# Ordering of the GpSimd relative-bias table setup in the layer A attention phase against the input phase's normalisation

A Trainium2 kernel in raw Bass, reviewed for correctness before it was run.

## The reference

~~~python
import math
import jax
import jax.numpy as jnp
from jax import lax
import numpy as np
D_MODEL = 1024
BATCH = 1
SEQ = 1024
DEPTH = 2
DEC_BATCH = 8
DEC_SEQ = 4
PAST_LEN = 512
PAGE_SIZE = 128
HEAD_DIM = 128
N_MIXERS = 2
DIL_GROUPS = ((128, 1), (512, 4), (2048, 16))
N_GROUPS = len(DIL_GROUPS)
HEADS_PER_GROUP = 4
N_HEADS_A = N_GROUPS * HEADS_PER_GROUP
WIDTH_A_QKV = N_HEADS_A * HEAD_DIM
WIDTH_A_OUT = HEADS_PER_GROUP * HEAD_DIM
N_MEM = 256
MEM_HEADS = 4
WIDTH_MEM = MEM_HEADS * HEAD_DIM
N_HEADS_B = 8
WIDTH_B = N_HEADS_B * HEAD_DIM
CONV_W = 4
CHUNK = 64
BRANCH_A = WIDTH_A_OUT + WIDTH_MEM
BRANCH_B = WIDTH_B + WIDTH_MEM
IN_A = 3 * WIDTH_A_QKV + WIDTH_MEM + BRANCH_A
IN_B = 3 * WIDTH_B + 2 * N_HEADS_B + WIDTH_MEM + BRANCH_B
N_LAYERS_A = (DEPTH + 1) // 2
N_LAYERS_B = DEPTH // 2
N_BUCKETS = 32
MAX_EXACT = N_BUCKETS // 2
MAX_DIST = 2048
EPS = 1e-6
NEG = -1e30
SCALE = HEAD_DIM ** -0.5
kernel_name = 'dilated_swa_gated_delta_hybrid_step'
def rmsnorm(x, w):
    xf = x.astype(jnp.float32)
    y = xf * lax.rsqrt(jnp.mean(xf * xf, axis=-1, keepdims=True) + EPS)
    return (y * w.astype(jnp.float32)).astype(x.dtype)
def l2norm(x):
    return x * lax.rsqrt(jnp.sum(x * x, axis=-1, keepdims=True) + EPS)
def rel_bucket(dist):
    df = jnp.maximum(dist, 1).astype(jnp.float32)
    large = MAX_EXACT + (jnp.log(df / MAX_EXACT) / math.log(MAX_DIST / MAX_EXACT)
                         * (N_BUCKETS - MAX_EXACT)).astype(jnp.int32)
    return jnp.where(dist < MAX_EXACT, dist, jnp.minimum(large, N_BUCKETS - 1))
def mem_attend(q, mk, mv):
    s = jnp.einsum('bthe,bmhe->bhtm', q, mk).astype(jnp.float32) * SCALE
    p = jax.nn.softmax(s, axis=-1).astype(mv.dtype)
    return jnp.einsum('bhtm,bmhe->bthe', p, mv)
def dilated_group_prompt(q, k, v, dil, win, bias_tab):
    B, T, H, hd = q.shape
    nb = win // dil
    span = nb * dil
    Tp = -(-T // span) * span
    nblk = Tp // span
    pad = ((0, 0), (0, Tp - T), (0, 0), (0, 0))
    qb, kb, vb = [jnp.pad(a, pad).reshape(B, nblk, nb, dil, H, hd) for a in (q, k, v)]
    def with_prev(a):
        prev = jnp.pad(a, ((0, 0), (1, 0), (0, 0), (0, 0), (0, 0), (0, 0)))[:, :-1]
        return jnp.concatenate([prev, a], axis=2)
    kk, vv = with_prev(kb), with_prev(vb)
    i = jnp.arange(nb)[:, None]
    j = jnp.arange(2 * nb)[None, :]
    dsub = i + nb - j
    band = (dsub >= 0) & (dsub <= nb)
    blk = jnp.arange(nblk)[:, None, None]
    valid = band[None] & ((blk * nb + j[None] - nb) >= 0)
    bias = bias_tab[rel_bucket(jnp.maximum(dsub, 0) * dil)].astype(jnp.float32)
    s = jnp.einsum('bnirhe,bnjrhe->bnrhij', qb, kk).astype(jnp.float32) * SCALE
    s = s + bias.transpose(2, 0, 1)
    s = jnp.where(valid[None, :, None, None], s, NEG)
    lse = jax.nn.logsumexp(s, axis=-1)
    p = jnp.exp(s - lse[..., None]).astype(v.dtype)
    o = jnp.einsum('bnrhij,bnjrhe->bnirhe', p, vv).reshape(B, Tp, H, hd)[:, :T]
    lse = lse.transpose(0, 1, 4, 2, 3).reshape(B, Tp, H)[:, :T]
    return o, lse
def dilated_group_sample(q, k, v, kbuf, vbuf, dil, win, bias_tab):
    B, T, H, hd = q.shape
    L = kbuf.shape[1]
    kc = jnp.concatenate([kbuf, k], axis=1)
    vc = jnp.concatenate([vbuf, v], axis=1)
    nk = win // dil + 1
    jd = jnp.arange(nk) * dil
    pos = PAST_LEN + jnp.arange(T)[:, None] - jd[None]
    idx = pos - (PAST_LEN - L)
    valid = (pos >= 0) & (idx >= 0)
    idx = jnp.clip(idx, 0, L + T - 1)
    kg = kc[:, idx]
    vg = vc[:, idx]
    bias = bias_tab[rel_bucket(jd)].astype(jnp.float32)
    s = jnp.einsum('bthe,btjhe->bthj', q, kg).astype(jnp.float32) * SCALE + bias.T
    s = jnp.where(valid[None, :, None, :], s, NEG)
    lse = jax.nn.logsumexp(s, axis=-1)
    p = jnp.exp(s - lse[..., None]).astype(v.dtype)
    o = jnp.einsum('bthj,btjhe->bthe', p, vg)
    keep = min(win, L + T)
    return o, lse, kc[:, L + T - keep:], vc[:, L + T - keep:]
def layer_a(h, mem_k, mem_v, w_in, w_out, rel_bias, bufs):
    B, T, _ = h.shape
    proj = h @ w_in
    q, k, v, qm, z = jnp.split(proj, [WIDTH_A_QKV, 2 * WIDTH_A_QKV, 3 * WIDTH_A_QKV,
                                      3 * WIDTH_A_QKV + WIDTH_MEM], axis=-1)
    q, k, v = [a.reshape(B, T, N_GROUPS, HEADS_PER_GROUP, HEAD_DIM) for a in (q, k, v)]
    outs, lses, new_bufs = [], [], []
    for g, (win, dil) in enumerate(DIL_GROUPS):
        bias_g = rel_bias[:, g * HEADS_PER_GROUP:(g + 1) * HEADS_PER_GROUP]
        if bufs is None:
            o, l = dilated_group_prompt(q[:, :, g], k[:, :, g], v[:, :, g], dil, win, bias_g)
            keep = min(win, T)
            nkb, nvb = k[:, T - keep:, g], v[:, T - keep:, g]
        else:
            o, l, nkb, nvb = dilated_group_sample(q[:, :, g], k[:, :, g], v[:, :, g],
                                                  bufs[2 * g], bufs[2 * g + 1], dil, win, bias_g)
        outs.append(o)
        lses.append(l)
        new_bufs.extend([nkb, nvb])
    alpha = jax.nn.softmax(jnp.stack(lses, axis=0), axis=0)
    o = jnp.einsum('gbth,gbthe->bthe', alpha.astype(h.dtype), jnp.stack(outs, axis=0))
    om = mem_attend(qm.reshape(B, T, MEM_HEADS, HEAD_DIM), mem_k, mem_v)
    branch = jnp.concatenate([o.reshape(B, T, WIDTH_A_OUT), om.reshape(B, T, WIDTH_MEM)], axis=-1)
    return (branch * jax.nn.silu(z)) @ w_out, new_bufs
def to_chunks(a, C, N):
    B, T = a.shape[:2]
    a = jnp.pad(a, [(0, 0), (0, N * C - T)] + [(0, 0)] * (a.ndim - 2))
    a = a.reshape((B, N, C) + a.shape[2:])
    return a.transpose((1, 0, 3, 2) + tuple(range(4, a.ndim)))
def gated_delta(q, k, v, g, beta, S0):
    B, T, H, dk = q.shape
    dv = v.shape[-1]
    C = min(CHUNK, T)
    N = -(-T // C)
    qc, kc, vc = to_chunks(q, C, N), to_chunks(k, C, N), to_chunks(v, C, N)
    gc = jnp.cumsum(to_chunks(g, C, N), axis=-1)
    bc = to_chunks(beta, C, N)
    tri = jnp.tril(jnp.ones((C, C), dtype=bool))
    strict = jnp.tril(jnp.ones((C, C), dtype=bool), -1)
    diff = gc[..., :, None] - gc[..., None, :]
    decay = jnp.where(tri, jnp.exp(jnp.where(tri, diff, 0.0)), 0.0)
    kb = kc * bc[..., None]
    lmat = jnp.where(strict, jnp.einsum('nbhik,nbhjk->nbhij', kb, kc) * decay, 0.0)
    rhs = jnp.concatenate([vc * bc[..., None], kb * jnp.exp(gc)[..., None]], axis=-1)
    sol = lax.linalg.triangular_solve(lmat, rhs, left_side=True, lower=True, unit_diagonal=True)
    u, w = sol[..., :dv], sol[..., dv:]
    aqk = jnp.einsum('nbhik,nbhjk->nbhij', qc, kc) * decay
    qg = qc * jnp.exp(gc)[..., None]
    g_last = gc[..., -1]
    kdec = kc * jnp.exp(g_last[..., None] - gc)[..., None]
    def step(S, xs):
        u_i, w_i, aqk_i, qg_i, kdec_i, gl_i = xs
        v_new = u_i - jnp.einsum('bhck,bhkv->bhcv', w_i, S)
        o_i = jnp.einsum('bhck,bhkv->bhcv', qg_i, S) + jnp.einsum('bhij,bhjv->bhiv', aqk_i, v_new)
        S = S * jnp.exp(gl_i)[..., None, None] + jnp.einsum('bhck,bhcv->bhkv', kdec_i, v_new)
        return S, o_i
    S, o = lax.scan(step, S0, (u, w, aqk, qg, kdec, g_last))
    o = o.transpose(1, 0, 3, 2, 4).reshape(B, N * C, H, dv)[:, :T]
    return o, S
def layer_b(h, mem_k, mem_v, w_in, conv_w, a_log, dt_bias, o_norm_w, w_out, conv_state, delta_state):
    B, T, _ = h.shape
    proj = h @ w_in
    qkv, b, a, qm, z = jnp.split(proj, [3 * WIDTH_B, 3 * WIDTH_B + N_HEADS_B,
                                        3 * WIDTH_B + 2 * N_HEADS_B,
                                        3 * WIDTH_B + 2 * N_HEADS_B + WIDTH_MEM], axis=-1)
    if conv_state is None:
        prefix = jnp.zeros((B, CONV_W - 1, 3 * WIDTH_B), qkv.dtype)
    else:
        prefix = conv_state.astype(qkv.dtype)
    xpad = jnp.concatenate([prefix, qkv], axis=1)
    conv = xpad[:, 0:T] * conv_w[0]
    for wi in range(1, CONV_W):
        conv = conv + xpad[:, wi:wi + T] * conv_w[wi]
    new_conv = xpad[:, T:]
    conv = jax.nn.silu(conv).astype(jnp.float32)
    q, k, v = [c.reshape(B, T, N_HEADS_B, HEAD_DIM) for c in jnp.split(conv, 3, axis=-1)]
    q = l2norm(q) * SCALE
    k = l2norm(k)
    beta = jax.nn.sigmoid(b.astype(jnp.float32))
    g = -jnp.exp(a_log.astype(jnp.float32)) * jax.nn.softplus(a.astype(jnp.float32)
                                                              + dt_bias.astype(jnp.float32))
    if delta_state is None:
        S0 = jnp.zeros((B, N_HEADS_B, HEAD_DIM, HEAD_DIM), jnp.float32)
        sdt = h.dtype
    else:
        S0 = delta_state.astype(jnp.float32)
        sdt = delta_state.dtype
    o, S = gated_delta(q, k, v, g, beta, S0)
    o = rmsnorm(o, o_norm_w).astype(h.dtype).reshape(B, T, WIDTH_B)
    om = mem_attend(qm.reshape(B, T, MEM_HEADS, HEAD_DIM), mem_k, mem_v).reshape(B, T, WIDTH_MEM)
    branch = jnp.concatenate([o, om], axis=-1) * jax.nn.silu(z)
    return branch @ w_out, new_conv, S.astype(sdt)
def setup_inputs(seed: int = 0) -> dict:
    key = jax.random.key(seed)
    ks = iter(jax.random.split(key, 32))
    def nrm(shape, scale):
        return jax.random.normal(next(ks), shape, jnp.float32) * scale
    def win(g):
        return (N_LAYERS_A, DEC_BATCH, min(DIL_GROUPS[g][0], PAST_LEN), HEADS_PER_GROUP, HEAD_DIM)
    mem_shape = (DEPTH, DEC_BATCH, N_MEM, MEM_HEADS, HEAD_DIM)
    dt = jnp.exp(jax.random.uniform(next(ks), (N_LAYERS_B, N_HEADS_B), jnp.float32,
                                    math.log(1e-3), math.log(1e-1)))
    return {
        'x_prompt': nrm((BATCH, SEQ, D_MODEL), 1.0),
        'x_sample': nrm((DEC_BATCH, DEC_SEQ, D_MODEL), 1.0),
        'cache_win_k0': nrm(win(0), 1.0),
        'cache_win_v0': nrm(win(0), 1.0),
        'cache_win_k1': nrm(win(1), 1.0),
        'cache_win_v1': nrm(win(1), 1.0),
        'cache_win_k2': nrm(win(2), 1.0),
        'cache_win_v2': nrm(win(2), 1.0),
        'state_conv': nrm((N_LAYERS_B, DEC_BATCH, CONV_W - 1, 3 * WIDTH_B), 1.0),
        'state_delta': nrm((N_LAYERS_B, DEC_BATCH, N_HEADS_B, HEAD_DIM, HEAD_DIM), 0.1),
        'cache_mem_k': nrm(mem_shape, 1.0),
        'cache_mem_v': nrm(mem_shape, 1.0),
        'mem_prompt': nrm((BATCH, N_MEM, D_MODEL), 1.0),
        'norm_w': 1.0 + nrm((DEPTH, D_MODEL), 0.02),
        'final_norm_w': 1.0 + nrm((D_MODEL,), 0.02),
        'rel_bias': nrm((N_BUCKETS, N_HEADS_A), 0.5),
        'w_in_a': nrm((N_LAYERS_A, D_MODEL, IN_A), D_MODEL ** -0.5),
        'w_out_a': nrm((N_LAYERS_A, BRANCH_A, D_MODEL), BRANCH_A ** -0.5),
        'w_in_b': nrm((N_LAYERS_B, D_MODEL, IN_B), D_MODEL ** -0.5),
        'conv_w': nrm((N_LAYERS_B, CONV_W, 3 * WIDTH_B), CONV_W ** -0.5),
        'a_log': jnp.log(jax.random.uniform(next(ks), (N_LAYERS_B, N_HEADS_B), jnp.float32, 1.0, 16.0)),
        'dt_bias': jnp.log(jnp.expm1(dt)),
        'o_norm_w': 1.0 + nrm((N_LAYERS_B, HEAD_DIM), 0.02),
        'w_out_b': nrm((N_LAYERS_B, BRANCH_B, D_MODEL), BRANCH_B ** -0.5),
        'w_mem_kv': nrm((DEPTH, D_MODEL, 2 * WIDTH_MEM), D_MODEL ** -0.5),
    }
def reference(x_prompt, x_sample, cache_win_k0, cache_win_v0, cache_win_k1, cache_win_v1,
              cache_win_k2, cache_win_v2, state_conv, state_delta, cache_mem_k, cache_mem_v,
              mem_prompt, norm_w, final_norm_w, rel_bias, w_in_a, w_out_a, w_in_b, conv_w,
              a_log, dt_bias, o_norm_w, w_out_b, w_mem_kv):
    xp, xs = x_prompt, x_sample
    Bp = x_prompt.shape[0]
    p_win = [[] for _ in range(2 * N_GROUPS)]
    s_win = [[] for _ in range(2 * N_GROUPS)]
    p_conv, p_delta, s_conv, s_delta, p_mk, p_mv = [], [], [], [], [], []
    for i in range(DEPTH):
        li = i // N_MIXERS
        hp = rmsnorm(xp, norm_w[i])
        hs = rmsnorm(xs, norm_w[i])
        mkv = jnp.einsum('bmd,de->bme', mem_prompt, w_mem_kv[i])
        mk_p = mkv[..., :WIDTH_MEM].reshape(Bp, N_MEM, MEM_HEADS, HEAD_DIM)
        mv_p = mkv[..., WIDTH_MEM:].reshape(Bp, N_MEM, MEM_HEADS, HEAD_DIM)
        p_mk.append(mk_p)
        p_mv.append(mv_p)
        if i % N_MIXERS == 0:
            yp, bp = layer_a(hp, mk_p, mv_p, w_in_a[li], w_out_a[li], rel_bias, None)
            ys, bs = layer_a(hs, cache_mem_k[i], cache_mem_v[i], w_in_a[li], w_out_a[li], rel_bias,
                             (cache_win_k0[li], cache_win_v0[li], cache_win_k1[li],
                              cache_win_v1[li], cache_win_k2[li], cache_win_v2[li]))
            for n in range(2 * N_GROUPS):
                p_win[n].append(bp[n])
                s_win[n].append(bs[n])
        else:
            yp, cp, dp = layer_b(hp, mk_p, mv_p, w_in_b[li], conv_w[li], a_log[li], dt_bias[li],
                                 o_norm_w[li], w_out_b[li], None, None)
            ys, cs, ds = layer_b(hs, cache_mem_k[i], cache_mem_v[i], w_in_b[li], conv_w[li],
                                 a_log[li], dt_bias[li], o_norm_w[li], w_out_b[li],
                                 state_conv[li], state_delta[li])
            p_conv.append(cp)
            p_delta.append(dp)
            s_conv.append(cs)
            s_delta.append(ds)
        xp = xp + yp
        xs = xs + ys
    y_prompt = rmsnorm(xp, final_norm_w)
    y_sample = rmsnorm(xs, final_norm_w)
    return (y_prompt, y_sample,
            jnp.stack(p_win[0]), jnp.stack(p_win[1]), jnp.stack(p_win[2]),
            jnp.stack(p_win[3]), jnp.stack(p_win[4]), jnp.stack(p_win[5]),
            jnp.stack(p_conv), jnp.stack(p_delta), jnp.stack(p_mk), jnp.stack(p_mv),
            jnp.stack(s_win[0]), jnp.stack(s_win[1]), jnp.stack(s_win[2]),
            jnp.stack(s_win[3]), jnp.stack(s_win[4]), jnp.stack(s_win[5]),
            jnp.stack(s_conv), jnp.stack(s_delta))
_drawn_inputs = setup_inputs
def setup_inputs(seed=0):
    import zlib
    import numpy as np
    out = dict(_drawn_inputs(seed))
    spreads = {}
    factors = {}
    for name, (base, spread) in spreads.items():
        noise = np.random.default_rng([zlib.crc32(name.encode()), seed]).standard_normal(out[name].shape)
        drawn = base * np.exp(spread * noise) if base else spread * noise
        out[name] = jnp.asarray(drawn.astype(out[name].dtype))
    for name, factor in factors.items():
        out[name] = (out[name] * factor).astype(out[name].dtype)
    return out
~~~

## The kernel before

This version failed with a data race:

~~~text
RaceCondition: Single-core race (core 0)
WRITE(arena) without proper synchronization with prior op READ(arena) which is DVE instruction #43, but this WRITE is only synchronized with DVE instructions through #41.
Prior Instruction I-507 : DVE TensorScalarPtr wait:S[in_dve]>=9 out=[dt.float32@arena_set+41794:[[52900, 32], [1, 1024]]] in=[dt.float32@arena_set+41794:[[52900, 32], [1, 1024]], dt.float32@arena_set+33576:[[52900, 32], [1, 1]], dt.float32@arena_set+44866:[[52900, 32], [1, 1024]]] op0=AluOpType.mult reverse0=False op1=AluOpType.mult reverse1=False apply_transpose=False is_tensor_scalar_addr=False is_scalar_tensor_tensor=True is_tensor_tensor_scan=False negate_second_output=False  update:S[in_normed]++1
Current Instruction I-6099 :  PL Memset out=[dt.float32@arena_set+45570:[[52900, 128], [1, 512]]] mode=Const constant=4048155338  update:S[b2_set]++1
~~~

Parts that the change does not touch are left out, as marked.

~~~python
import math
from contextlib import ExitStack
import numpy as np
import concourse.bass as bass
from concourse import mybir
from concourse.alu_op_type import AluOpType as ALU
F32 = mybir.dt.float32
ACT = mybir.ActivationFunctionType
AX = mybir.AxisListType.X
P = 128
D = 1024
KD = D // P
SEQ = 1024
NT = SEQ // P
NB, DT = 8, 4
NS = NB * DT
TOK = SEQ + NS
E = 128
H = 4
GROUPS = ((128, 1), (512, 4), (2048, 16))
PAST = 512
QKV_A = 3 * H * E
HB = 8
WB = HB * E
NMEM = 256
CW = 4
NBUCKET = 32
EPS = 1e-6
NEG = -1e30
SCALE = E ** -0.5
OW = E + 2
PART = TOK // 3
TAIL = SEQ - 2 * PART
RING = 4
LEVELS = 7
# ... lines 36 to 84 left out
NMATS = M_HSEL + 1
# ... lines 86 to 88 left out
class Chain:
    def __init__(self, nc, eng, name):
        self.eng, self.sem, self.n = eng, nc.alloc_semaphore(name), 0
# ... lines 92 to 95 left out
class Ring:
    def __init__(self, nc, tile, block_of):
        self.slots, self.block_of, self.begun = tile, block_of, 0
        self.loaded = [nc.alloc_semaphore(f"weights_loaded{i}") for i in range(RING)]
        self.used = nc.alloc_semaphore("weights_used")
# ... lines 101 to 108 left out
def build(nc, ins, outs):
# ... lines 110 to 114 left out
    dram = lambda name, shape: nc.dram_tensor(name, shape, F32, kind="Internal").ap()
# ... lines 116 to 121 left out
    sb = nc.alloc_sbuf_tensor("arena", [P, size], F32)
# ... lines 123 to 139 left out
    NMB = 8
    B0 = NMB
    NSTAGE = 4 * H
    BM = B0 + 3 * NSTAGE
# ... lines 144 to 156 left out
    M_BLOCKS = [(0, 0), (0, 1), (0, 2), (0, 3), (1, 0), (1, 1), (1, 2), (2, 0), (2, 1), (1, 3), (3, 0), (3, 1),
                (2, 2), (2, 3), (3, 2), (3, 3)]
    M_AT = {x: n for n, x in enumerate(M_BLOCKS)}
# ... lines 160 to 183 left out
    bank = [nc.alloc_psum_tensor(f"bank{i}", [P, 512], F32) for i in range(8)]
    copies = nc.alloc_semaphore("copies")
    stored = {n: nc.alloc_semaphore(f"stored_{n}") for n in (
        "mem", "kv", "new_rows", "x1", "state", "conv", "sample_states0", "sample_states1", "y0", "y1")}
    gate_in = nc.alloc_semaphore("gate_inputs")
    w_out_in = [nc.alloc_semaphore(f"w_out_in{l}") for l in range(2)]
    w_out_late = nc.alloc_semaphore("w_out_late")
    phase_sems = []
    def sem(name):
        phase_sems.append(nc.alloc_semaphore(name))
# ... lines 194 to 215 left out
    WO_EARLY = (0, 1, 2, 7)
    const_in, tab_in, mats_in = (nc.alloc_semaphore(n) for n in ("const_in", "tab_in", "mats_in"))
    NTAB = 3 + H
# ... lines 219 to 222 left out
    NCOPY = 6 * NB // 2
# ... lines 224 to 227 left out
    XT = NT + 1
    TILES = [XT, XT + 1] + list(range(XT))
# ... lines 230 to 244 left out
    FRONT = [("tile", XT), ("tile", XT + 1), ("block", 0), ("block", 1), ("tile", 0), ("tile", 1), ("block", 2),
# ... lines 246 to 248 left out
    x_in = [sem(f"in_x_loaded{n}") for n in range(NT + 3)]
    (eps_set, id_in, w_in, sq, root, normed, tr, ev_a, ev_v, mem_ev, mem_tr, mem_tev, rel_in, rel_set, tab_mm) = (
        sem(f"in_{n}") for n in ("eps_set", "ident", "w_in", "sq", "root", "normed", "tr", "ev_a", "ev_v", "mem_read",
                                 "mem_turned", "mem_turned_read", "rel_in", "rel_set", "table_mm"))
    tab_row, tab_out = nc.alloc_semaphore("table_row"), nc.alloc_semaphore("table_out")
    tab_copied, b2_set = nc.alloc_semaphore("table_copied"), nc.alloc_semaphore("b2_set")
# ... lines 255 to 313 left out
    def _(pe):
# ... lines 315 to 322 left out
        def tile(n):
            r, x = rows_in(n), TILES.index(n)
            if n < XT:
                pe.wait_ge(normed, n + 1)
            else:
                pe.wait_ge(x_in[n], 16)
# ... lines 329 to 392 left out
    def _(dve):
        own = Chain(nc, dve, "in_dve")
        def norm(n):
# ... lines 396 to 400 left out
            nc.vector.scalar_tensor_tensor(out=xs[0:r, n], in0=xs[0:r, n], scalar=stat[0:r, 32 + n:33 + n],
                                           in1=wb[0:r], op0=ALU.mult, op1=ALU.mult).then_inc(normed, 1)
        def mem_turned(b):
            dve.wait_ge(mem_tr, b + 1)
# ... lines 405 to 441 left out
    PIECES = [(0, 0), (0, 1), (1, 0), (1, 1), (2, 0), (2, 1), (0, 2), (1, 2), (2, 2)]
    EARLY, NEARLY = 5, 3
    A_TILES = list(range(NT - 1)) + [NT, NT - 1]
# ... lines 445 to 447 left out
    NC, NPRE = 11, 16
    BEGIN = 20
    SETS = ((win_sources(ck0, ck1, ck2), win_sources(cv0, cv1, cv2), 3), (mem_sources(cmk, 0), mem_sources(cmv, 0), 2))
    tiles = [[(b, c) for g in range(nset) for b in range(NB) for c in range(len(kc_)) if kc_[c][1] == g]
             for kc_, _, nset in SETS]
    NTL = [len(t) for t in tiles]
# ... lines 454 to 473 left out
    ldp = [nc.alloc_semaphore(f"cache_ready{n}") for n in range(NPRE)]
# ... lines 475 to 502 left out
    Z = [[Z_small[0], Z_wide, Z_small[1]], [Z_mem[:, 0:NB, :], Z_mem[:, NB:2 * NB, :]]]
# ... lines 504 to 510 left out
    ENT = (14, 14, 16, 12)
    EBASE = (0, 14, 28, 44, 56)
# ... lines 513 to 528 left out
    PARTS = [(j, k) for j in range(1, 9) for k in range(KD)]
    TURNS = (6, 6, 8, 0)
    FIRST = [max(n - 2, 0) for n in TURNS]
# ... lines 532 to 690 left out
                    beside(s, PARTS[t + 2:t + 3])
                    turn(e + 4 + t, [(c, permuted(qkv[:, s % 2, 1], g, us[c])) for c in range(2)])
            for u in range(8):
                scores(s, u)
                if u:
                    turn_probs(s, u - 1)
                beside(s, parts_beside(g, u))
                if s == NSTAGE - 1:
                    mem_block(u)
                if u:
                    values(s, u - 1)
                if u and s == NSTAGE - 1:
                    mem_turn(u - 1)
            turn_probs(s, 7)
            if s + 2 < NSTAGE:
                piece(s + 2, 0, range(KD - 4 if g == 3 else KD))
            if s == NSTAGE - 1:
                mem_turn(7)
            values(s, 7)
            if g == 3:
                pe.wait_ge(comb_o, h + 1)
                for t in range(4):
                    turn(EBASE[3] + 56 * h + 8 + t, [(c, ocomb[:, 2 * t + c, :]) for c in range(2)])
                    if s + 2 < NSTAGE:
                        piece(s + 2, 0, (KD - 4 + t,))
                    else:
                        first_out_unit(t)
    @block.scalar
    def _(act):
        def piece(s, j):
            i, part_ = j // 3, j % 3
            b, h, g = 3 * s + i, s // 4, s % 4
            if j == 0:
                after(act, o_read, 8 * (s - 1))
                if g == 1:
                    after(act, t_read, EBASE[4] * h)
            f = ACT.Silu if g == 3 and i else ACT.Copy
            if part_ < 2:
                act.wait_ge(pj_done, 2 * b + part_ + 1)
            else:
                act.wait_ge(ring.used, B0 + b + 1)
            n = PART if part_ < 2 else TAIL
            src, dst = bank[part_][:, 0:n], qkv[:, s % 2, i, part_ * PART:part_ * PART + n]
            if g in (1, 2):
                dil = GROUPS[g][1]
                src = src.rearrange("e (i r) -> e i r", r=dil)
                dst = qkv[:, s % 2, i, 0:SEQ].rearrange("e (r i) -> e i r", r=dil)[:, part_ * PART // dil:
                                                                                      (part_ * PART + n) // dil]
            m = nc.scalar.activation(dst, src, f)
            if part_ == 2:
                if g < 3:
                    dst = (qs, ks, vs)[i][:, g, h * NS:(h + 1) * NS]
                else:
                    dst = (qms[:, h * NS:(h + 1) * NS], zs[:, h, :], zs[:, H + h, :])[i]
                m = nc.scalar.activation(dst, bank[2][:, TAIL:PART], f)
            m.then_inc(pj_read, 1)
        def exps(s, u):
            g, x = s % 4, unit(s, u)
            c = 0 if wide(g, u) else P
            act.wait_ge(mx_done, x + 1)
            if g == 3:
                nm, l = stat[:, u:u + 1], stat[:, 8 + u:9 + u]
                after(act, p_norm, 8 * (s // 4) + u - 7)
            else:
                o = ow if g else og[0]
                nm, l = o[:, u, E:E + 1], o[:, u, E + 1:E + 2]
            nc.scalar.activation(pr[:, x % 2, c:256], sS[:, x % 2, c:256], ACT.Exp, bias=nm,
                                 accum_out=l).then_inc(p_done, 1)
        for j in range(9):
            piece(0, j)
        for s in range(NSTAGE):
            more = s + 1 < NSTAGE
            if more:
                piece(s + 1, 0)
            for u in range(8):
                if unit(s, u) >= 2:
                    act.wait_ge(pv_done, unit(s, u) - 1)
                exps(s, u)
                if s % 4 == 3 and u == 4:
                    act.wait_ge(comb_w, s // 4 * 2 + 1)
                    nc.scalar.activation(wcomb[:, 1, :], wcomb[:, 0, :], ACT.Exp).then_inc(comb_e, 1)
                if more:
                    for j in ended_beside(s % 4, u):
                        piece(s + 1, j)
                else:
                    act.wait_ge(ring.used, BM + u + 1)
                    if u >= 4:
                        after(act, m1_tr, u - 1)
                    nc.scalar.copy(mkT[:, H + u, :] if u < 4 else vT_m[:, u % 2], bank[u % 2][:, 0:NMEM]
                                   ).then_inc(m1_ev, 1)
    @block.vector
    def _(dve):
        own = Chain(nc, dve, "dve_a")
        def turned(e, dst, w=256, lo=0):
            dve.wait_ge(t_done, e + 1)
            nc.vector.tensor_copy(dst, tB[e % 2][:, lo:lo + w]).then_inc(t_read, 1)
        def top(s, u):
            g, x, h = s % 4, unit(s, u), s // 4
            c = 0 if wide(g, u) else P
            dve.wait_ge(sc_done, x + 1)
            after(dve, p_done, x - 1)
            if g == 3:
                i = nc.vector.tensor_scalar(sS[:, x % 2, :], sB[x % 2][:, 0:256], SCALE, None, ALU.mult)
            else:
                bias = b2[:, h, :] if g == 2 else b01[:, g * H + h, c:256]
                i = nc.vector.scalar_tensor_tensor(out=sS[:, x % 2, c:256], in0=sB[x % 2][:, c:256], scalar=SCALE,
                                                   in1=bias, op0=ALU.mult, op1=ALU.add)
            i.then_inc(sc_read, 1)
            dve.wait_ge(sc_read, x + 1)
            nm = stat[:, u:u + 1] if g == 3 else (ow if g else og[0])[:, u, E:E + 1]
            nc.vector.reduce_max(nm, sS[:, x % 2, c:256], axis=AX, negate=True).then_inc(mx_done, 1)
        def normed(s, u):
            g, x, h = s % 4, unit(s, u), s // 4
            if g == 3:
                dve.wait_ge(p_done, x + 1)
                own(nc.vector.reciprocal(stat[:, 16 + u:17 + u], stat[:, 8 + u:9 + u]))
                nc.vector.tensor_scalar(pr[:, x % 2, :], pr[:, x % 2, :], stat[:, 16 + u:17 + u], None,
                                        ALU.mult).then_inc(p_norm, 1)
        def probs_turned(s, u):
            g, x, h = s % 4, unit(s, u), s // 4
            e = EBASE[g] + 56 * h + ENT[g] - (8 if g < 3 else 12) + u
            c = 0 if wide(g, u) else P
            turned(e, pT[:, x % 2, c:256], 256 - c, c)
        def outputs(s, u):
            g, x, h = s % 4, unit(s, u), s // 4
            dve.wait_ge(pv_done, x + 1)
            if g == 3:
                i = nc.vector.tensor_tensor(brT[:, H + h, u * P:(u + 1) * P], oB[:, 0:P],
                                            qkv[:, s % 2, 2, u * P:(u + 1) * P], ALU.mult)
            else:
                i = nc.vector.tensor_copy((ow if g else og[0])[:, u, 0:E], oB[:, 0:P])
            i.then_inc(o_read, 1)
        def weights(h):
            dve.wait_ge(og_in, 16 * 2 * (h + 1))
            nm = [og[g][:, :, E] for g in range(3)]
            l = [og[g][:, :, E + 1] for g in range(3)]
            e = [wcomb[:, 1, g * NT:(g + 1) * NT] for g in range(3)]
            m, r = wcomb[:, 3, 0:NT], wcomb[:, 3, NT:2 * NT]
            own(nc.vector.tensor_tensor(m, nm[0], nm[1], ALU.min))
            own(nc.vector.tensor_tensor(m, m, nm[2], ALU.min))
            for g in range(3):
                i = nc.vector.tensor_tensor(wcomb[:, 0, g * NT:(g + 1) * NT], m, nm[g], ALU.subtract)
            i.then_inc(comb_w, 1)
            dve.wait_ge(comb_e, h + 1)
            for g in range(3):
                own(nc.vector.tensor_tensor(wcomb[:, 2, g * NT:(g + 1) * NT], e[g], l[g], ALU.mult))
            own(nc.vector.tensor_tensor(r, wcomb[:, 2, 0:NT], wcomb[:, 2, NT:2 * NT], ALU.add))
            own(nc.vector.tensor_tensor(r, r, wcomb[:, 2, 2 * NT:3 * NT], ALU.add))
            own(nc.vector.reciprocal(m, r))
            for g in range(3):
                i = nc.vector.tensor_tensor(wcomb[:, 2, g * NT:(g + 1) * NT], e[g], m, ALU.mult)
            i.then_inc(comb_w, 1)
        def mem_turned(b):
            dve.wait_ge(m1_tr, b + 1)
            dst = (mk_tok if b < 4 else mv)[:, 2:4, (b % 4) * E:(b % 4 + 1) * E]
            nc.vector.tensor_copy(dst, bank[2][:, 0:NMEM].rearrange("p (c e) -> p c e", e=E)).then_inc(m1_tev, 1)
        for s in range(NSTAGE):
            h, g = s // 4, s % 4
            e = EBASE[g] + 56 * h
            if g < 3:
                after(dve, kv_out, 16 * (8 * h + (0, 2, 4)[g]))
                for t in range(4):
                    turned(e + t, vtok[:, 2 * t:2 * t + 2, :])
                for t, u in enumerate(((6, 4) if g == 0 else (4, 6) if g == 1 else (0, 2, 4, 6))):
                    turned(e + 4 + t, ktok[:, u:u + 2, :])
            if g == 2:
                dve.wait_ge(og_out, 16 * (4 * h + 2))
            if g == 1:
                after(dve, og_out, 16 * 4 * h)
            if s == 0:
                dve.wait_ge(tab_in, 16 * NTAB)
            if s == 1:
                dve.wait_ge(mats_in, 16)
                for t in range(3):
                    own(nc.vector.tensor_tensor(bias_s[:, 2 * t + 1, :], bias_s[:, 2 * t + 1, :], mat(M_SBLK),
                                                ALU.add))
            for u in range(8):
                top(s, u)
                if u:
                    probs_turned(s, u - 1)
                normed(s, u)
                if u:
                    outputs(s, u - 1)
                if u and s == NSTAGE - 1:
                    mem_turned(u - 1)
                if g == 3 and u == 4:
                    weights(h)
            probs_turned(s, 7)
            if s == NSTAGE - 1:
                mem_turned(7)
            outputs(s, 7)
            if g == 3:
                for t in range(4):
                    e = EBASE[3] + 56 * h + 8 + t
                    dve.wait_ge(t_done, e + 1)
                    nc.vector.tensor_tensor(brT[:, h, t * 256:(t + 1) * 256], tB[e % 2][:, 0:256],
                                            qkv[:, s % 2, 1, t * 256:(t + 1) * 256], ALU.mult).then_inc(t_read, 1)
    @block.gpsimd
    def _(pool):
        own = Chain(nc, pool, "pool_a")
        tables_in(pool)
        for h in range(H):
            copy_cache(pool, *((ck1, sk1, 512, DT), (cv1, sv1, 512, DT), (ck2, sk2, 512, 0),
                               (cv2, sv2, 512, 0))[h])
            if h == H - 1:
                pool.wait_ge(sc_read, 8 * (NSTAGE - 1))
                for v in Z_small:
                    own(nc.gpsimd.memset(v, 0.0))
                for g in (0, 2):
                    own(nc.gpsimd.tensor_copy(spread(0, g), gathered(0, g, q_of[0](g))))
            pool.wait_ge(comb_w, 2 * h + 2)
            after(pool, t_read, EBASE[4] * h)
            w = lambda g: wcomb[:, 2, g * NT:(g + 1) * NT].unsqueeze(2).to_broadcast([P, NT, E])
            own(nc.gpsimd.tensor_tensor(ocomb[:, :, :], og[0][:, :, 0:E], w(0), ALU.mult))
            own(nc.gpsimd.tensor_tensor(og[1][:, :, 0:E], og[1][:, :, 0:E], w(1), ALU.mult))
            own(nc.gpsimd.tensor_tensor(og[2][:, :, 0:E], og[2][:, :, 0:E], w(2), ALU.mult))
            own(nc.gpsimd.tensor_tensor(ocomb[:, :, :], ocomb[:, :, :], og[1][:, :, 0:E], ALU.add))
            nc.gpsimd.tensor_tensor(ocomb[:, :, :], ocomb[:, :, :], og[2][:, :, 0:E], ALU.add).then_inc(comb_o, 1)
        pool.wait_ge(comb_o, H)
        nc.gpsimd.memset(Z_wide, 0.0)
    SMAX, SNORM = {("key", 1, 1): 0, ("val", 0, 1): 1}, {("key", 1, 5): 0, ("val", 0, 5): 1}
    SEXP = {("key", 1, 3): 0, ("val", 0, 3): 1}
    wo = wo_a
    at[0] = rbase + 8 * D
    xs = take(2, D)
    assert at[0] == Z_at
    at[0] = Z_at + 4 * NB * P
    new_2 = take(2, P)
    sm_ = take(2, 4)
    wb, junk, xo = take(D), take(D), take(2, D)
    new_4 = ring_words[:, 7 * 512:7 * 512 + 4 * P].rearrange("p (n c) -> p n c", c=P)
    kn = [new_4[:, 0, :], new_4[:, 1, :], new_2[:, 0, :]]
    vn = [new_4[:, 2, :], new_4[:, 3, :], new_2[:, 1, :]]
    pn = kn
    osum = upper[:, NS * P:NS * P + P]
    kT = mkT[:, 0:H, :].rearrange("p a b -> p (a b)").rearrange("p (n c) -> p n c", c=512)
    S_rows = mv[:, 0:2, :].rearrange("p a b -> p (a b)")
    S_a = [S_rows[:, 0:6 * P].rearrange("p (n c) -> p n c", c=P), S_rows[:, 6 * P:8 * P].rearrange("p (n c) -> p n c", c=P)]
    wba = upper[:, 0:256].rearrange("p (k c) -> p k c", c=32)
    ad = upper[:, 256:272].rearrange("p (a c) -> p a c", a=2)
    wrow = upper[0:96, 384:384 + P]
    crow = upper[0:24, 512:512 + 3 * WB]
    def own_rows(a, i, h):
        b, c = tiles[a][i]
        _, g, ts = SETS[a][0][c]
        return Z[a][g][:, b if ts is None else b * DT + ts, h * NS:(h + 1) * NS]
    rows = lambda o: P if A_TILES[o] < NT else NS
    BY0, BT0, BK0, BS, BV = 0, 2, 4, 6, 7
    ldc = [sem(f"wa_cache_loaded{i}") for i in range(NC)]
    krd = [sem(f"wa_turn_read{i}") for i in range(2)]
    ldx = [sem(f"wa_x_loaded{i}") for i in range(2)]
    wlate = [sem(f"wa_weights_in{i}") for i in range(4)]
    WORDER = list(WO_EARLY) + [k for k in range(8) if k not in WO_EARLY]
    (zz, qz, ktd, nsd, nev, std, ssr, smx, sexp, sn, ptv, vd, oc, ob) = (
        sem(f"wa_{n}") for n in ("zeroed", "queries_spread", "turned", "new_scores", "new_read", "scores", "scores_read",
                                 "max", "exp", "softmax", "probs_spread", "values", "sums_copied", "sample_out"))
    (w_in, yd, yds, ya, sq, root, nm, tr, eva, evv, spd, spr) = (sem(f"wa_{n}") for n in (
        "norm_w_in", "y_done", "sample_y_done", "y_added", "squared", "root", "normed", "x_turned", "read_act", "read_dve",
        "sample_parts", "sample_parts_read"))
    outd, xout = stored["new_rows"], stored["x1"]
    NUNIT = 16 * NT
    LAST_SPLIT = 1 + max(nth[loads[n][:2]] for n in home_of if home_of[n][0] >= 7 and loads[n][2])
    LAST = BEGIN + NUNIT
    def unit_at(t):
        if t < 2 * BEGIN + 6:
            return t // 2 + 3 if t and t % 2 == 0 else None
        return t - BEGIN if t - BEGIN < NUNIT else None
    def event(t, phase):
        u = (unit_at(t) or 0) - phase
        return u // 16 - 1 if u >= 16 and u % 16 == 0 and u // 16 <= NT - 1 else None
    SQ_AT, NM_AT, TURN_AT, EV_AT = 1, 2, 6, 8
    early_done = sem("wa_first_projections")
    S_ROW, LAST_ROW = NT - 1, NT
    U0 = 16 * (NT - 1)
    U_SUMS, U_TURN, U_OUT, U_PARTS, U_COPIES, U_FOLD = (U0 + n for n in (1, 2, 4, 5, 7, 9))
    U_ADD, U_SQ, U_NORM, U_HALF, U_XT, U_EV = (U0 + n for n in (10, 11, 12, 13, 14, 15))
    @block.sync
    def _(sp):
        def load(n):
            x, last, _ = home_of[n]
            if last is not None:
                pa, pi, pkv = loads[last]
                if pkv == 0:
                    sp.wait_ge(ktd, turns[("key", pa, pi)] + 1)
                else:
                    sp.wait_ge(vd, nth[(pa, pi)] + 1)
            elif x >= 7:
                sp.wait_ge(ktd, turns[("key", *order[NPRE - 1])] + 1)
            sp.dma_start(home(n), cache_source(n)).then_inc(ldc[x], 16)
        sp.wait_ge(t_read, EBASE[4] * H)
        sp.wait_ge(o_read, 8 * NSTAGE)
        for i, k in enumerate(WORDER[4:]):
            sp.dma_start(wo[:, k, :], w_out_a[0][k * P:(k + 1) * P]).then_inc(wlate[i], 16)
        for n in range(NPRE, len(loads)):
            load(n)
        sp.wait_ge(vd, NTL[0])
        sp.dma_start(wrow, conv_w[0].rearrange("w (b p) -> (w b) p", p=P)).then_inc(gate_in, 16)
        sp.dma_start(crow, state_conv[0].rearrange("b w c -> (b w) c")).then_inc(gate_in, 16)
        sp.dma_start(wba[:, :, 0:16], w_in_b[0][:, 3 * WB:3 * WB + 2 * HB].rearrange("(k p) c -> p k c", p=P)
                     ).then_inc(gate_in, 16)
        sp.dma_start(ad[:, 0, :], a_log.to_broadcast([P, HB])).then_inc(gate_in, 16)
        sp.dma_start(ad[:, 1, :], dt_bias.to_broadcast([P, HB])).then_inc(gate_in, 16)
        with nc.allow_non_contiguous_dma(reason="128 words, once"):
            sp.dma_start(onw, o_norm_w.rearrange("a e -> e a")).then_inc(gate_in, 16)
        sp.wait_ge(vd, NTL[0] + NTL[1])
        ring.load(sp, B1 + RING)
    @block.gpsimd
    def _(pool):
        def x_load(n):
            if n >= 2:
                pool.wait_ge(nm, n - 1)
                pool.wait_ge(xout, 16 * (n - 1))
            pool.dma_start(xs[0:rows(n), n % 2], x0_of(n)).then_inc(ldx[n % 2], 16)
        def store(n):
            pool.wait_ge(ya, 2 * (n + 1))
            pool.dma_start(x1[tok_cols(A_TILES[n])], xs[0:rows(n), n % 2]).then_inc(xout, 16)
        nc.gpsimd.tensor_copy(spread(0, 1), gathered(0, 1, q_of[0](1))).then_inc(qz, 1)
        pool.dma_start(wb, norm_w[1].unsqueeze(0).to_broadcast([P, D])).then_inc(w_in, 16)
        x_load(0)
        x_load(1)
        nc.gpsimd.memset(Z_mem, 0.0).then_inc(zz, 1)
        pool.wait_ge(zz, 1)
        for g in range(2):
            nc.gpsimd.tensor_copy(spread(1, g), gathered(1, g, q_of[1](g))).then_inc(qz, 1)
        pool.wait_ge(nev, 2)
        for src, dsts in ((kn, (sk0, sk1, sk2)), (vn, (sv0, sv1, sv2))):
            for g in range(3):
                m = dsts[g].shape[2]
                for h in range(H):
                    pool.dma_start(dsts[g][0, :, m - DT:m, h, :], src[g][h * NS:(h + 1) * NS, :]).then_inc(outd, 16)
        for n in range(NT + 1):
            store(n)
            if n + 2 <= NT:
                x_load(n + 2)
    @block.tensor
    def _(pe):
        def turn_bank(name):
            w = turns[name]
            after(pe, krd[w % 2], w // 2)
            return bank[BK0 + w % 2]
        def scores(a, i):
            w = turns[("key", a, i)]
            g = SETS[a][0][tiles[a][i][1]][1]
            pe.wait_ge(krd[w % 2], w // 2 + 1)
            if i == in_set[a][g][0] and (a, g) != (0, 0):
                pe.wait_ge(qz, 1 if not a else 2 + g)
            if (a, i) == (1, 0):
                pe.wait_ge(ssr, 1)
            for h in range(H):
                x = nc.tensor.matmul(bank[BS][h * NS:(h + 1) * NS, g * P:(g + 1) * P], own_rows(a, i, h),
                                     kT[:, w % 2, h * P:(h + 1) * P],
                                     start=i == in_set[a][g][0], stop=i == in_set[a][g][-1])
            x.then_inc(std, 1)
        def turn_probs(a):
            pe.wait_ge(sn, a + 1)
            for part_ in range(2 - a):
                o = turn_bank(("probs", a, part_))
                n = 4 if not part_ and not a else 2
                for k in range(n):
                    x = nc.tensor.transpose(o[:, k * P:(k + 1) * P], S_a[a][:, 4 * part_ + k, :], ident)
                x.then_inc(ktd, 1)
        def cache_in(n):
            if n < NPRE:
                pe.wait_ge(ldp[n], 16)
            else:
                pe.wait_ge(ldc[home_of[n][0]], 16 * home_of[n][2])
        def values(a, i):
            b = bank[BS if a else BV]
            j = NTL[0] + NTL[1] + nth[(a, i)]
            cache_in(j)
            if not i:
                pe.wait_ge(ptv, (6, 8)[a])
                pe.wait_ge(ssr, a + 1)
                if not a:
                    for g in range(3):
                        nc.tensor.matmul(b[:, 0:P], pn[g], vn[g], start=g == 0, stop=False)
            for h in range(H):
                x = nc.tensor.matmul(b[h * NS:(h + 1) * NS, 0:P], own_rows(a, i, h), tile_cols(j, h),
                                     start=a == 1 and i == 0, stop=i == NTL[a] - 1)
            x.then_inc(vd, 1)
        def sample_step(t):
            kind, a, i = steps[t]
            if kind == "new":
                o = turn_bank(("new", 0, i))
                for g in range(3):
                    x = nc.tensor.transpose(o[:, g * P:(g + 1) * P], (ks, vs)[i][:, g, :], ident)
                x.then_inc(ktd, 1)
                if i:
                    for g in range(3):
                        x = nc.tensor.matmul(bank[BV][:, g * P:(g + 1) * P], qs[:, g, :], ks[:, g, :],
                                             start=True, stop=True)
                    x.then_inc(nsd, 1)
            elif kind == "key":
                j = nth[(a, i)]
                cache_in(j)
                o = turn_bank(("key", a, i))
                for h in range(H):
                    x = nc.tensor.transpose(o[:, h * P:(h + 1) * P], tile_cols(j, h), ident)
                x.then_inc(ktd, 1)
            elif kind == "probs":
                turn_probs(a)
# ... lines 1092 to 1225 left out
    def _(dve):
        own = Chain(nc, dve, "wa_dve")
        def add(n, half):
# ... lines 1229 to 1237 left out
            nc.vector.tensor_tensor(xs[0:r, n % 2, c], y[0:r, :], xs[0:r, n % 2, c], ALU.add).then_inc(ya, 1)
        def normed(n):
            r = rows(n)
            dve.wait_ge(root, n + 1)
# ... lines 1242 to 1305 left out
        for t in range(LAST):
# ... lines 1307 to 1339 left out
            if u == U_NORM:
                normed(S_ROW)
            if u == U_HALF:
                add(LAST_ROW, 0)
            if u == U_EV:
                evacuate(S_ROW)
            if event(t, NM_AT) is not None:
                normed(event(t, NM_AT))
            if event(t, EV_AT) is not None:
                evacuate(event(t, EV_AT))
        add(LAST_ROW, 1)
        normed(LAST_ROW)
        evacuate(LAST_ROW)
    layer_a.close()
# ... lines 1354 to 1359 left out
    AT, MT = (take(NT, P) for _ in range(2))
    LT = take(4, P)
# ... lines 1362 to 1365 left out
    X = [None] + [sb_row.rearrange("p (c e) -> p c e", e=32) for sb_row in
# ... lines 1367 to 1374 left out
    S = take(2, P)
    cst = take(24, NB * (CW - 1))
    cwT = take(CW, 24)
    NG = 66
# ... lines 1379 to 1381 left out
    MQ, ZM = (rbase + 16100, rbase + TOK), (rbase + 16100 + TOK, rbase + 3 * TOK)
# ... lines 1383 to 1385 left out
    ZO = ((rbase, rbase + 2 * TOK), (rbase + 6 * TOK, rbase + 7 * TOK))
# ... lines 1387 to 1400 left out
    GR = ((0, 4), (4, 8))
    NPB = 9
    NWB = 5
    NG_ = 2 * HB
    RSLOT = {0: (0, "a"), 1: (0, "b"), 2: (0, "c"), 4: (1, "a"), 5: (1, "b"), 6: (1, "c"),
             8: (2, "a"), 9: (2, "b"), 10: (2, "c"), 12: (3, "a"), 13: (3, "b"), 14: (3, "c")}
    SLOTS = range(16)
    PREP = {0: ("rl", "ra"), 1: ("kt", "vt"), 2: ("kk", "qk"), 3: ("m",)}
    AT_SS, AT_ROOTS, AT_INV, AT_LOGS, AT_FACTORS, AT_OT = 3, 4, 5, 6, 7, 9
# ... lines 1410 to 1459 left out
    RQ, RK, LK, NC_, KD_, BI, RW, SO = range(8)
# ... lines 1461 to 1470 left out
    PER_HEAD = NPB * KD
    IN_B = 12
    units = [(h, j, k) for h in range(HB) for j in range(NPB) for k in range(KD)]
    units += [(HB, j, k) for j in range(IN_B) for k in range(KD)]
    AHEAD = 24
    NORM_AT = 64
# ... lines 1477 to 2114 left out
    WO_B = [offset(13200), offset(13200 + D), offset(4 * TOK), offset(5 * TOK), mkT_at, mkT_at + 2048,
            offset(9984), offset(9984 + D), offset(9984 + 2 * D), MQ[0], ZM[0], mkT_at + 1024]
    wo_b = lambda k: sb[:, WO_B[k]:WO_B[k] + D]
    (p2, pr2d, sc2, scr2, mx2, ex2, nm2, tn2, tr2, pv2, or2, zo2, nct, ncr) = (sem(f"m_{n}") for n in (
        "piece_done", "piece_read", "scores", "scores_read", "max", "exp", "normed", "turned", "turned_read",
        "values", "values_read", "gated", "conv_turned", "conv_read"))
    nco = stored["conv"]
    NP2 = 3 * len(M_BLOCKS)
    FIRST_M, LAST_M = IN_B + 3, 2
# ... lines 2124 to 2238 left out
    def _(dve):
        own = Chain(nc, dve, "m_dve")
        for t in range(6):
            dve.wait_ge(nct, t + 1)
            nc.vector.tensor_copy(conv_rows[:, 4 * t:4 * t + 4, :].rearrange("p a b -> p (a b)"),
                                  bank[5 + t % 2][0:27, :]).then_inc(ncr, 1)
        def normed(s, u):
            x = 8 * s + u
            dve.wait_ge(ex2, x + 1)
# ... lines 2248 to 2259 left out
        for s in range(H):
            after(dve, pr2d, queries_read(s))
            for u in range(8):
# ... lines 2263 to 2269 left out
                if u:
                    turned(s, u - 1)
                normed(s, u)
                if u:
                    outputs(s, u - 1)
# ... lines 2275 to 2289 left out
    ORDER_B = (0, 1, 2, 3, 4, 5, 6, 8, 9, 10, 7, 11)
# ... lines 2291 to 2316 left out
    NQ = 2 * NB
    NK = 2 * NB
# ... lines 2319 to 2330 left out
    SMAX, SEXP, SNORM = ("ks", 1), ("ks", 4), ("ks", 7)
# ... lines 2332 to 2334 left out
    NUNIT = per_tile * NT
    SAMPLE_AT = per_tile * (NT - 1)
# ... lines 2337 to 2345 left out
    (w_in, yd, ya, sq_x, root, nm, spd, spr) = (sem(f"wb_{n}") for n in (
        "norm_w_in", "y_done", "y_added", "squared", "root", "normed", "sample_parts", "sample_parts_read"))
    (dsq, dpe, ddv, dac, du, dks, dsu, dsv, dvx) = (sem(f"d_{n}") for n in (
        "squares", "pe", "dve", "act", "unit", "state_products", "update", "updated", "expanded"))
# ... lines 2350 to 2358 left out
    FIRST_UNITS = 4
    LAST = NUNIT // 2
# ... lines 2361 to 2692 left out
    def _(dve):
# ... lines 2694 to 2696 left out
        def add(o, half):
# ... lines 2698 to 2703 left out
            nc.vector.tensor_tensor(xs[0:r, o % 2, c], y[0:r, :], xs[0:r, o % 2, c], ALU.add).then_inc(ya, 1)
        def normed(o):
            r = rows(o)
            dve.wait_ge(root, o + 1)
# ... lines 2708 to 2734 left out
        for t in range(LAST):
# ... lines 2736 to 2827 left out
            for u in units_at(t):
# ... lines 2829 to 2831 left out
                if u % per_tile == 2 and u > 2 and u <= SAMPLE_AT + 2:
                    normed(u // per_tile - 1)
                if u == SAMPLE_AT + 5:
                    add(NT - 1, 0)
                    add(NT - 1, 1)
                if u == SAMPLE_AT + 8:
                    normed(NT - 1)
        add(NT, 1)
        normed(NT)
    layer_b.close()
INS = ['x_prompt', 'x_sample', 'cache_win_k0', 'cache_win_v0', 'cache_win_k1', 'cache_win_v1', 'cache_win_k2',
# ... lines 2843 to 2851 left out
def kernel(**inputs):
# ... lines 2853 to 2857 left out
    ins = [nc.dram_tensor(n, a.shape, mybir.dt.from_np(a.dtype), kind="ExternalInput").ap()
           for n, a in arrays.items()]
    shapes = out_shapes()
    outs = [nc.dram_tensor(f"out_{i}", s, F32, kind="ExternalOutput").ap() for i, s in enumerate(shapes)]
# ... lines 2862 to 2865 left out
~~~

## The change

The GpSimd program of layer A fills the group-2 bias table `b2` with the mask value and then brings the bias tables in, in arena words that the input phase used for the norm weights. The change makes GpSimd wait until the vector engine has normalised all `NT + 1` row tiles before `tables_in(pool)` starts. The reported write-after-read race on the arena should then be ordered by the semaphore that the norm already increments.

~~~diff
--- before.py
+++ after.py
@@ -887,8 +887,9 @@
                                             qkv[:, s % 2, 1, t * 256:(t + 1) * 256], ALU.mult).then_inc(t_read, 1)
     @block.gpsimd
     def _(pool):
         own = Chain(nc, pool, "pool_a")
+        pool.wait_ge(normed, NT + 1)
         tables_in(pool)
         for h in range(H):
             copy_cache(pool, *((ck1, sk1, 512, DT), (cv1, sv1, 512, DT), (ck2, sk2, 512, 0),
                                (cv2, sv2, 512, 0))[h])
~~~

## The check

The check is the build for the chip, then a run in the instruction-level simulator with its race detector on. The run must end, and the outputs must be finite and agree with the reference within bounds. The ways it can end:

A. it passes
B. a data race: two accesses to the same memory (SBUF, PSUM or DRAM) that nothing orders, a PSUM bank conflict among them
C. a semaphore race: a wait that different increments can meet, or an increment or clear that is not ordered with a wait and can change what the wait sees
D. deadlock or hang: instructions wait on each other for ever, whether the build finds the cycle, the simulator stops, or the run times out
E. NaN or inf turns up in an output or on the way
F. wrong values: finite, but they differ from the reference by more than the check allows
G. a read of memory that was never written or still holds another tile's data, or an access out of bounds
H. the build refuses the kernel: no space, an operand or instruction that the hardware rules do not allow, or a check of the builder such as low-precision accumulation
I. the chip stops the program with an error

## The review, before the run

**The reported overlap.** The memset writes words 45570 to 46081 (`[1, 512]`). The norm reads `wb` at 44866, 1024 words, so up to 45889. They share 45570 to 45889. Instruction #43 has 32 partitions and reads its scalar at 33576. Its `xs` slice starts at 41794, exactly three tiles below `wb`. With `NT + 3` = 11 tiles in `xs`, that is n = 8, the sample tile. Its wait `S[in_dve]>=9` fits nine norms with one chained instruction each. So #43 is the last norm, and the memset knew DVE only through #41.

**The count.** `norm(n)` ends with `.then_inc(normed, 1)`. PE waits `pe.wait_ge(normed, n + 1)` for every n below `XT` = `NT + 1` = 9, so nine increments must arrive. The new wait asks for 9. A wait for 8 would have left #43 open. All increments come from one engine in program order, so the ninth implies that the earlier norms are complete. No other visible increment of this semaphore exists.

**The name.** Layer A's DVE function defines a local `def normed(s, u)`, but that lies inside another function's scope. In the GpSimd function `normed` resolves to the build-level semaphore. Later visible phases bind `nm` or `nm2` at build level, not `normed`.

**Life of the semaphore.** `normed` comes from `sem(...)`, which records it in `phase_sems`. `tab_copied` and `b2_set` come straight from `nc.alloc_semaphore`. If `phase_sems` were cleared between the input phase and layer A, the wait would hang. The race report argues against a barrier there that includes GpSimd, since such a barrier would have ordered #43. Layer A's `t_read` and `o_read` are also still waited on in the following output-projection section. The visible scope ends are `layer_a.close()` and `layer_b.close()`. A clear before the first is unlikely, though that code is not shown.

**Deadlock.** The wait sits after GpSimd's input-phase program. The norms need input rows, norm weights and the root, all input-phase work. DVE first needs the tables at `dve.wait_ge(tab_in, 16 * NTAB)`, in layer A's stage 0, after the norms. In the failing run #43 came before this memset, so it does not depend on the memset. No cycle is visible.

**Other users of the same words.** The memset's last 192 words lie beyond `wb`. If that area is the squares' scratch, ACT writes it before the root, and the norm follows the root. The ninth `normed` therefore orders those writes transitively. The load of `wb` precedes the norms that read it.

**The table DMAs.** They follow the wait in GpSimd's program. Their targets are not shown. If the 2048 words of `b01` end at 45570, they start at 43522 and cover part of `xs[9]`, all of `xs[10]` and part of `wb`. Tiles 9 and 10 are the memory rows, which PE transposes first (`FRONT` starts with `("tile", XT), ("tile", XT + 1)`). Their evacuation should precede the ninth norm on DVE. The danger would be a target over `xs[7]` or `xs[8]`: PE transposes each of those after its own norm, so the ninth `normed` alone does not cover that read. This is the place that deserves the least trust.

**Downstream.** DVE reads `b01` and `b2` only after all `NTAB` loads complete. GpSimd's `comb_w` and `t_read` waits are unchanged. The delay only moves GpSimd later, and layer A's consumers already wait for it. No shape, dtype, PSUM access or arithmetic changes, so values, initialisation and build rules are as before. The earlier run stopped at this memset, so it vouches for nothing after it.

Chances: A 0.70, B 0.16, C 0.02, D 0.05, E 0.01, F 0.03, G 0.01, H 0.01, I 0.01.

Forecast: A

## The result

The version failed with a data race.

~~~text
RaceCondition: Single-core race (core 0)
WRITE(arena) without proper synchronization with prior op WRITE(arena) which is Pool instruction #57, but this WRITE is only synchronized with Pool instructions through #56.
Prior Instruction I-6179 :  PL Memset wait:S[combined]>=4 out=[dt.float32@arena_set+18688:[[52900, 128], [1, 4096]]] mode=Const constant=0 
Current Instruction I-6423 :  PL TensorCopy out=[dt.float32@arena_set+18688:[[52900, 128], [129, 32], [32, 4]]] in=[dt.float32@arena_set+31232:[[52900, 128], [1, 32], [32, 4]]]  update:S[wa_queries_spread]++1
~~~

## The repair

A later version passed the same check. Against the failing version:

~~~diff
--- before.py
+++ after.py
@@ -902,19 +902,19 @@
             pool.wait_ge(comb_w, 2 * h + 2)
             after(pool, t_read, EBASE[4] * h)
             w = lambda g: wcomb[:, 2, g * NT:(g + 1) * NT].unsqueeze(2).to_broadcast([P, NT, E])
             own(nc.gpsimd.tensor_tensor(ocomb[:, :, :], og[0][:, :, 0:E], w(0), ALU.mult))
             own(nc.gpsimd.tensor_tensor(og[1][:, :, 0:E], og[1][:, :, 0:E], w(1), ALU.mult))
             own(nc.gpsimd.tensor_tensor(og[2][:, :, 0:E], og[2][:, :, 0:E], w(2), ALU.mult))
             own(nc.gpsimd.tensor_tensor(ocomb[:, :, :], ocomb[:, :, :], og[1][:, :, 0:E], ALU.add))
             nc.gpsimd.tensor_tensor(ocomb[:, :, :], ocomb[:, :, :], og[2][:, :, 0:E], ALU.add).then_inc(comb_o, 1)
         pool.wait_ge(comb_o, H)
-        nc.gpsimd.memset(Z_wide, 0.0)
+        own(nc.gpsimd.memset(Z_wide, 0.0))
     SMAX, SNORM = {("key", 1, 1): 0, ("val", 0, 1): 1}, {("key", 1, 5): 0, ("val", 0, 5): 1}
     SEXP = {("key", 1, 3): 0, ("val", 0, 3): 1}
     wo = wo_a
     at[0] = rbase + 8 * D
     xs = take(2, D)
     assert at[0] == Z_at
     at[0] = Z_at + 4 * NB * P
     new_2 = take(2, P)
     sm_ = take(2, 4)
@@ -1000,18 +1000,20 @@
         def x_load(n):
             if n >= 2:
                 pool.wait_ge(nm, n - 1)
                 pool.wait_ge(xout, 16 * (n - 1))
             pool.dma_start(xs[0:rows(n), n % 2], x0_of(n)).then_inc(ldx[n % 2], 16)
         def store(n):
             pool.wait_ge(ya, 2 * (n + 1))
             pool.dma_start(x1[tok_cols(A_TILES[n])], xs[0:rows(n), n % 2]).then_inc(xout, 16)
         nc.gpsimd.tensor_copy(spread(0, 1), gathered(0, 1, q_of[0](1))).then_inc(qz, 1)
+        pool.wait_ge(t_read, EBASE[4] * H)
+        pool.wait_ge(o_read, 8 * NSTAGE)
         pool.dma_start(wb, norm_w[1].unsqueeze(0).to_broadcast([P, D])).then_inc(w_in, 16)
         x_load(0)
         x_load(1)
         nc.gpsimd.memset(Z_mem, 0.0).then_inc(zz, 1)
         pool.wait_ge(zz, 1)
         for g in range(2):
             nc.gpsimd.tensor_copy(spread(1, g), gathered(1, g, q_of[1](g))).then_inc(qz, 1)
         pool.wait_ge(nev, 2)
         for src, dsts in ((kn, (sk0, sk1, sk2)), (vn, (sv0, sv1, sv2))):
~~~

## Which parts matter

Each of these was run through the same check:

- only the part of the repair at lines 911 to 911 (from `nc.gpsimd.memset(Z_wide, 0.0)`) of the failing version: failed with a data race ("RaceCondition: Single-core race (core 0) / WRITE(arena) without proper synchronization with prior op READ(arena) which is PE instruction #2115, but this WRITE is only synchronized with PE instructions through #2078. The current op is SDMA packets on SWDGE queue 0 (qPoolDynamic) engines 0,1,2,3,4,5,6,7,8,9,10,11,12,13,14,15 (#26 on engine 0). / Prior Instruction I-3651 :  PE Matmult out=[dt.float32@bank1_set:[[512, 128], [1, 256]]] in=[dt.float32@arena_set+47970:[[52900, 128], [1, 256]], dt.float32@arena_set+26368:[[52900, 128], [1, 128]]] start_tensor_ca")
- only the part of the repair at lines 1009 to 1009 (from `pool.dma_start(wb, norm_w[1].unsqueeze(0).to_broadcast([P, D])).then_i`) of the failing version: failed with a data race, as before

## Why

**What the change did.** The added `pool.wait_ge(normed, NT + 1)` closed the race it was aimed at. The memset against the DVE norm is no longer reported, and the passing version keeps the line. With that race gone, the run reached an older fault in the same GpSimd program, and a run with only that one mended reached a second.

**The fault reported.** Layer A's GpSimd function ends with

`pool.wait_ge(comb_o, H)`
`nc.gpsimd.memset(Z_wide, 0.0)`

The first instruction of the next section's GpSimd function is

`nc.gpsimd.tensor_copy(spread(0, 1), gathered(0, 1, q_of[0](1))).then_inc(qz, 1)`

The memset increments nothing, and nothing waits between the two.

- The tool's prior instruction carries `wait:S[combined]>=4`, which is `comb_o` with `H` = 4. It writes 4096 words from 18688.
- The copy writes `[129, 32], [32, 4]` from the same start. Its last offset is 31 × 129 + 3 × 32 = 4095, so every word it writes lies inside the memset.
- The table `Z` says the same: entry `Z[0][1]` is `Z_wide`.
- The wait on `comb_o` covers Pool up to the last `tensor_tensor`, hence "only synchronized with Pool instructions through #56" while the memset is #57.
- PE's `pe.wait_ge(qz, ...)` waits for the copy. It does not order the copy after the memset.

**Repair, first part.** `own(nc.gpsimd.memset(Z_wide, 0.0))` puts the memset on the engine's chain, so later Pool work waits for its completion. The body of `Chain` is left out. Its effect shows in the run with this part alone: the Pool report is gone and another race comes first. The order it gives is real, so this is a cure.

**The second fault.** In that run a SWDGE DMA writes arena words that PE instruction #2115 reads, while Pool knows PE only through #2078. After the copy, GpSimd issues the `wb` load, `x_load(0)` and `x_load(1)`. `x_load` has waits only under `if n >= 2:`, so none of the three waits for PE to finish layer A. GpSimd's latest visible knowledge of PE comes through `comb_w` for the last head. For that head `weights(h)` is called in stage 15 at `u == 4`, when PE still has units to do.

The sync program of the same section does wait before reusing layer A's space: `sp.wait_ge(t_read, EBASE[4] * H)` and `sp.wait_ge(o_read, 8 * NSTAGE)`.

**Repair, second part.** The same two waits go before the three loads.

- `EBASE[4] * H` is 56 × 4 = 224. The last turn of the last head has index 44 + 168 + 8 + 3 = 223, so 224 covers it.
- `8 * NSTAGE` is 128 output reads, eight in each of the 16 stages. DVE makes each read after `pv_done`.
- PE's matmuls complete in program order, so its earlier operand reads are finished by then.

This is also a real order, not a silenced check.

**Both parts are needed.** The waits alone failed as before, because they stand after the copy. The memset alone ran into the second race.

**Not settled.** The second report, cut off as printed here, does not show the DMA's target, so which of the three loads collides is open. Whether the matmul belongs to `mem_block` is open too. A 256-column output in `bank1` fits that, but the function and the banks of `sB` are left out.

## On a chip

For the Pool pair, harm is not shown: the Trainium skill page "GPSIMD Engine Reference" has each core serve the same 16 partitions in every instruction, and the stale case it measured is a read of partitions that another core wrote; if the zeros did land late, they would wipe the spread queries. The DMA against the PE read is a hazard on the chip as well, since the skill page "Trainium Architecture — The Big Picture" calls unsynchronised concurrent access to the same memory a real hazard; PE could multiply overwritten words if the load lands first, and no run shown measures whether it does.

## The review in hindsight

The trace of the first race was right: the last norm, the count of nine, and no deadlock all held, and that report disappeared. The doubt about the table DMAs brought no report.

The gap is under Downstream: "The delay only moves GpSimd later, and layer A's consumers already wait for it." That holds for the effect of the new line, but it does not ask whether the rest of the Pool program was already ordered. The review then wrote that the earlier run "vouches for nothing after it", yet did not check the order of GpSimd's later instructions and put 0.70 on a pass.

Reading GpSimd's program on into the next section would have pointed to both faults in printed lines, though the addresses behind the second are not printed. `own(nc.gpsimd.memset(v, 0.0))` for `Z_small` stands twelve lines above the bare `nc.gpsimd.memset(Z_wide, 0.0)`, and the following section opens with a copy into `spread(0, 1)`, matching `Z[0][1]`. `Z_mem` gets `zz` and a wait before its copies, while `Z_wide` gets neither. In that section SP waits on `t_read` and `o_read` before it loads, and the GpSimd loads have no such wait for the norm weights and the first two tiles.

## What to carry to other kernels

The race detector's report here named one race at a time, so a fix for it says nothing about the code that runs later; read the repaired engine's program on to its end and into the next section. Look for a write with no increment followed by another write to the same buffer on the same engine, above all where sibling buffers are chained or waited on. Where two engines begin to reuse an earlier phase's memory, compare their waits: if one waits for that phase's readers and the other does not, find what orders the second.
